# A change to a kernel

A Trainium2 kernel in Tile. Each change is traced through the code before it is run; then its result is given, and at the end why.

## The inputs

From the reference program:

~~~python
D_MODEL = 2048
BATCH = 1
SEQ = 256
DEPTH = 2
N_A_LAYERS = DEPTH // 2
N_B_LAYERS = DEPTH - N_A_LAYERS
NSA_HEADS = 16
NSA_KV_HEADS = 4
NSA_GROUP = NSA_HEADS // NSA_KV_HEADS
NSA_HEAD_DIM = D_MODEL // NSA_HEADS
CMP_BLOCK = 32
CMP_STRIDE = 16
CMP_HIDDEN = 4 * NSA_HEAD_DIM
SEL_BLOCK = 64
SEL_TOPK = 16
WINDOW = 512
FORCE_SCORE = 1.0e4
NSA_IN_COLS = NSA_HEADS * NSA_HEAD_DIM + 6 * NSA_KV_HEADS * NSA_HEAD_DIM + 3 * NSA_HEADS
DIFF_HEADS = 16
DIFF_KV_HEADS = 4
DIFF_GROUP = DIFF_HEADS // DIFF_KV_HEADS
DIFF_HEAD_DIM = D_MODEL // (2 * DIFF_HEADS)
DIFF_KV_COLS = DIFF_KV_HEADS * 2 * DIFF_HEAD_DIM * 2
D_FF = 4 * D_MODEL
ROPE_THETA = 500000.0
ROPE_FRACTION = 4
Q_BLOCK = 128
NORM_EPS = 1e-6
kernel_name = "yoco_nsa_diffattn_hybrid"
_drawn_inputs = setup_inputs
def setup_inputs(seed: int = 0) -> dict:
    key = jax.random.key(seed)
    ks = jax.random.split(key, 20)
    f32 = jnp.float32
    nrm = lambda k, shape, s: jax.random.normal(k, shape, f32) * s
    dk, d = NSA_HEAD_DIM, DIFF_HEAD_DIM
    return {
        "x": nrm(ks[0], (BATCH, SEQ, D_MODEL), 1.0),
        "attn_norm_g": 1.0 + nrm(ks[1], (DEPTH, D_MODEL), 0.02),
        "mlp_norm_g": 1.0 + nrm(ks[2], (DEPTH, D_MODEL), 0.02),
        "final_norm_g": 1.0 + nrm(ks[3], (D_MODEL,), 0.02),
        "nsa_w_in": nrm(ks[4], (N_A_LAYERS, D_MODEL, NSA_IN_COLS), D_MODEL ** -0.5),
        "nsa_cmp_pos": nrm(ks[5], (N_A_LAYERS, 2, CMP_BLOCK, dk), 0.1),
        "nsa_cmp_w1": nrm(ks[6], (N_A_LAYERS, 2, CMP_BLOCK * dk, CMP_HIDDEN), (CMP_BLOCK * dk) ** -0.5),
        "nsa_cmp_w2": nrm(ks[7], (N_A_LAYERS, 2, CMP_HIDDEN, dk), CMP_HIDDEN ** -0.5),
        "nsa_w_out": nrm(ks[8], (N_A_LAYERS, D_MODEL, D_MODEL), D_MODEL ** -0.5),
        "kv_norm_g": 1.0 + nrm(ks[9], (D_MODEL,), 0.02),
        "kv_w_shared": nrm(ks[10], (D_MODEL, DIFF_KV_COLS), D_MODEL ** -0.5),
        "diff_w_q": nrm(ks[11], (N_B_LAYERS, D_MODEL, 2 * DIFF_HEADS * d), D_MODEL ** -0.5),
        "diff_lambda": nrm(ks[12], (N_B_LAYERS, 4, d), 0.1),
        "diff_subln_g": 1.0 + nrm(ks[13], (N_B_LAYERS, 2 * d), 0.02),
        "diff_w_out": nrm(ks[14], (N_B_LAYERS, DIFF_HEADS * 2 * d, D_MODEL), D_MODEL ** -0.5),
        "mlp_w_up": nrm(ks[15], (DEPTH, D_MODEL, D_FF), D_MODEL ** -0.5),
        "mlp_w_down": nrm(ks[16], (DEPTH, D_FF, D_MODEL), D_FF ** -0.5),
    }
def setup_inputs(seed=0):
    import zlib
    import numpy as np
    out = dict(_drawn_inputs(seed))
    spreads = {}
    factors = {'attn_norm_g': 6.256, 'final_norm_g': 2.935, 'kv_norm_g': 6.159, 'diff_subln_g': 7.152}
    for name, (base, spread) in spreads.items():
        noise = np.random.default_rng([zlib.crc32(name.encode()), seed]).standard_normal(out[name].shape)
        drawn = base * np.exp(spread * noise) if base else spread * noise
        out[name] = __import__('jax').numpy.asarray(drawn.astype(out[name].dtype))
    for name, factor in factors.items():
        out[name] = (out[name] * factor).astype(out[name].dtype)
    return out
~~~

## The kernel

This version passes the check below.

~~~python
import heapq
import math
from contextlib import ExitStack
import concourse.bass as bass
import concourse.tile as tile
from concourse import mybir
from concourse._compat import with_exitstack
F32 = mybir.dt.float32
F32R = mybir.dt.float32r
AF = mybir.ActivationFunctionType
ALU = mybir.AluOpType
AX = mybir.AxisListType
P = 128
S = 256
D = 2048
NH = 16
DFF = 8192
EPS = 1e-6
NEG = -3.0e38
FLOOR = -1.0e38
WAIT_A = (2.0, 12.5, 4.0, 1.5, 7.0)
WAIT_B = (1.0, 8.5, 5.0, 5.5, 9.0, 7.0)
LAMBDA_INIT = 0.8 - 0.6 * math.exp(-0.3 * 1)
@with_exitstack
def kernel_body(
    ctx: ExitStack,
    tc: tile.TileContext,
    x_in: bass.AP,
    attn_norm_g: bass.AP,
    mlp_norm_g: bass.AP,
    final_norm_g: bass.AP,
    nsa_w_in: bass.AP,
    nsa_cmp_pos: bass.AP,
    nsa_cmp_w1: bass.AP,
    nsa_cmp_w2: bass.AP,
    nsa_w_out: bass.AP,
    kv_norm_g: bass.AP,
    kv_w_shared: bass.AP,
    diff_w_q: bass.AP,
    diff_lambda: bass.AP,
    diff_subln_g: bass.AP,
    diff_w_out: bass.AP,
    mlp_w_up: bass.AP,
    mlp_w_down: bass.AP,
    consts: bass.AP,
    out: bass.AP,
):
    nc = tc.nc
    cp = ctx.enter_context(tc.tile_pool(name="cp", bufs=1))
    sm = ctx.enter_context(tc.tile_pool(name="sm", bufs=2))
    sb = ctx.enter_context(tc.tile_pool(name="sb", bufs=2))
    pp = ctx.enter_context(tc.tile_pool(name="pp", bufs=2, space=bass.MemoryType.PSUM))
    uid = [0]
    def name(s):
        uid[0] += 1
        return f"{s}_{uid[0]}"
    BUFS = dict(raw=4, wh=4, wl=4, big=4, kv=4, q=3, qth=2, qtl=2, sa=2, sbt=2,
                psh=1, psl=1, pwh=1, pwl=1,
                ss=2, rs=2, rb=1, nrs=1, mx=3, den=3, sq=2)
    SMALL = ("ss", "rs", "nrs", "mx", "den", "sq")
    def T(shape, tag, dt=F32):
        return (sm if tag in SMALL else sb).tile(shape, dt, tag=tag, name=name(tag), bufs=BUFS[tag])
    PB = dict(acc=4, tp=4)
    def PT(tag):
        return pp.tile([P, 512], F32, tag=tag, name=name(tag), bufs=PB[tag])
    clock = [0.0]
    tasks = []
    seq = [0]
    class Task:
        def __init__(self, gen):
            self.gen = gen
            self.done = False
    def put(task, delay):
        seq[0] += 1
        heapq.heappush(tasks, (clock[0] + delay, seq[0], task))
    def spawn(gen, delay=0.0):
        task = Task(gen)
        put(task, delay)
        return task
    def step():
        _, _, task = heapq.heappop(tasks)
        try:
            put(task, next(task.gen))
        except StopIteration:
            task.done = True
    def tick():
        if tasks and tasks[0][0] <= clock[0]:
            step()
    def drain(*todo):
        for task in todo:
            while not task.done:
                clock[0] = max(clock[0], tasks[0][0])
                step()
    class Slots:
        def __init__(self, n):
            self.n = n
        def take(self):
            while self.n == 0:
                yield 0.3
            self.n -= 1
        def give(self):
            self.n += 1
    s_q, s_s, s_p, s_o = Slots(2), Slots(2), Slots(1), Slots(1)
    def mm(o, l, r, start, stop, shared=False):
        nc.tensor.matmul(o, lhsT=l, rhs=r, start=start, stop=stop, skip_group_check=shared)
        clock[0] += max(o.shape[-1], 256) / 2400.0
    def transpose(o, i, idn):
        nc.tensor.transpose(o, i, idn)
        clock[0] += 0.11
    def mm3(o, lh, ll, rh, rl, start, stop):
        mm(o, lh, rh, start, False)
        mm(o, lh, rl, False, False)
        mm(o, ll, rh, False, stop)
    def split(h, l, src, scale=None):
        if scale is None:
            nc.scalar.activation(h, src, AF.Copy)
            nc.vector.tensor_tensor(l, src, h.bitcast(F32), ALU.subtract)
        else:
            nc.scalar.activation(h, src, AF.Copy, scale=scale)
            nc.vector.scalar_tensor_tensor(l, src, scale, h.bitcast(F32), ALU.mult, ALU.subtract)
    ctx.enter_context(tc.manual_schedule(engines={mybir.EngineType.PE, mybir.EngineType.SP}))
    cst = cp.tile([P, 640], F32, name="cst")
    ident = cst[:, 0:128]
    cmask = cst[:, 128:384]
    vmask = cst[:, 384:448]
    cm2 = cmask.rearrange("p (a q) -> p a q", a=2)
    cosA = cst[:, 448:512].rearrange("p (t r) -> p t r", t=2)
    sinA = cst[:, 512:576].rearrange("p (t r) -> p t r", t=2)
    cosB = cst[:, 576:608].rearrange("p (t r) -> p t r", t=2)
    sinB = cst[:, 608:640].rearrange("p (t r) -> p t r", t=2)
    grow_a = T([32, P], "psh")
    nc.scalar.dma_start(grow_a, attn_norm_g.rearrange("l (k p) -> (l k) p", p=P))
    nc.scalar.dma_start(ident, consts[:, 0:128])
    x = [cp.tile([P, 2, 512], F32, name=f"x{c}") for c in range(4)]
    xv = x_in[0].rearrange("(t p) c -> p t c", p=P)
    nc.gpsimd.dma_start(cst[:, 128:640], consts[:, 128:640])
    grow = T([P, P], "psl")
    nc.vector.memset(grow, 0.0)
    nc.gpsimd.dma_start(grow[0:32, :], mlp_norm_g.rearrange("l (k p) -> (l k) p", p=P))
    nc.gpsimd.dma_start(grow[32:48, :], kv_norm_g.rearrange("(k p) -> k p", p=P))
    nc.gpsimd.dma_start(grow[48:49, :], diff_subln_g)
    nc.gpsimd.dma_start(grow[64:128, :], nsa_cmp_pos[0].rearrange("j l d -> (j l) d"))
    gates = cp.tile([P, 2, 48], F32, name="gates")
    gcol = cp.tile([P, 32], F32, name="gcol")
    gcol2 = cp.tile([P, P], F32, name="gcol2")
    pcol = gcol2[:, 64:128]
    lnh = cp.tile([P, 2], F32, name="lnh")
    nc.gpsimd.memset(lnh, -0.5)
    warm = cp.tile([P, 2], F32, name="warm")
    nc.scalar.activation(warm, lnh, AF.Exp)
    def g_attn(layer, k):
        return gcol[:, layer * 16 + k:layer * 16 + k + 1]
    def g_mlp(layer, k):
        return gcol2[:, layer * 16 + k:layer * 16 + k + 1]
    def g_kv(k):
        return gcol2[:, 32 + k:33 + k]
    plan = []
    def add_units(w, rows, c0):
        for r in rows:
            plan.append(w[r * 512:(r + 1) * 512, c0:c0 + 512])
    win = nsa_w_in[0]
    for c in (4, 5):
        add_units(win, range(4), c * 512)
    order_c = [(6, 0, 0), (7, 0, 4), (8, 1, 0), (9, 1, 4)]
    for c, j, u0 in order_c:
        for u in range(4):
            add_units(win, [u], c * 512)
            add_units(nsa_cmp_w1[0, j], [u0 + u], 0)
    for c in range(4):
        add_units(win, range(4), c * 512)
    def out_order():
        return ([(0, 0), (1, 0), (0, 1), (1, 1), (2, 0), (2, 1), (3, 0), (3, 1)] + [(2, 2), (3, 2), (0, 2), (1, 2)]
                + [(c, 3) for c in range(4)])
    OUT_FIRST = {(c, 0) for c in range(4)} | {(c, 2) for c in range(4)} | {(2, 3), (3, 3)}
    OUT_LAST = {(c, 1) for c in range(4)} | {(2, 2), (3, 2)} | {(c, 3) for c in range(4)}
    for c, g in out_order():
        add_units(nsa_w_out[0], [g], c * 512)
    def down_order(last):
        if not last:
            return [(c, u) for c in range(4) for u in range(4)]
        return ([(c, u) for c in range(2) for u in range(4)] + [(c, u) for c in (2, 3) for u in range(3)]
                + [(2, 3), (3, 3)])
    def mlp_plan(layer):
        for G in range(4):
            for c in range(4):
                add_units(mlp_w_up[layer], range(4), G * 2048 + c * 512)
            for c, u in down_order(layer == 1 and G == 3):
                add_units(mlp_w_down[layer], [4 * G + u], c * 512)
    mlp_plan(0)
    for c in range(2):
        add_units(kv_w_shared, range(4), c * 512)
    for c in range(4):
        add_units(diff_w_q[0], range(4), c * 512)
    for c, g in out_order():
        add_units(diff_w_out[0], [g], c * 512)
    mlp_plan(1)
    raws = {}
    units = {}
    pos = dict(raw=0, split=0, use=0)
    def issue_raw():
        i = pos["raw"]
        if i >= len(plan):
            return
        pos["raw"] += 1
        hv = []
        for hf in range(2):
            r = T([P, 2, 512], "raw")
            nc.sync.dma_start(r, plan[i][hf * 256:(hf + 1) * 256].rearrange("(k p) c -> p k c", p=P))
            hv.append(r)
        raws[i] = hv
    def issue_split():
        i = pos["split"]
        if i >= len(plan):
            return
        pos["split"] += 1
        us = []
        for r in raws.pop(i):
            h = T([P, 2, 512], "wh", F32R)
            l = T([P, 2, 512], "wl", F32R)
            split(h, l, r)
            us.append((h, l))
        units[i] = us
    def advance():
        with tc.high_priority():
            while pos["raw"] < min(len(plan), pos["use"] + 4):
                issue_raw()
            while pos["split"] < min(len(plan), pos["use"] + 2):
                issue_split()
    def next_unit():
        advance()
        i = pos["use"]
        pos["use"] += 1
        return units.pop(i)
    def unit_mm(us, ps, lhs, start, stop, ts_=(0, 1)):
        for kk in range(4):
            wh, wl = us[kk // 2]
            h, l = lhs(kk)
            for t in ts_:
                ts = slice(t * P, (t + 1) * P)
                mm3(ps[t], h[:, ts], l[:, ts], wh[:, kk % 2, :], wl[:, kk % 2, :],
                    start and kk == 0, stop and kk == 3)
                tick()
    def new_stats():
        return T([P, 2, 4], "ss"), T([P, 2], "rs")
    def stat_tile(ss, c, t):
        junk = T([P, 512], "sa")
        nc.scalar.activation(junk, x[c][:, t, :], AF.Square, accum_out=ss[:, t, c:c + 1])
    def stat_chunk(ss, c):
        for t in range(2):
            stat_tile(ss, c, t)
    def finish_stats(ss, rs):
        nc.vector.tensor_reduce(rs, ss, AX.X, ALU.add)
        nc.vector.tensor_scalar(rs, rs, 1.0 / D, EPS, ALU.mult, ALU.add)
        nc.gpsimd.tensor_tensor(rs, rs, lnh[:, 0:rs.shape[1]], ALU.pow)
    def xt_chunk(c, sets):
        for pr in range(2):
            if pr:
                yield 0.8
            tp = PT("tp")
            for kk in range(2):
                k = pr * 2 + kk
                for t in range(2):
                    transpose(tp[:, kk * 256 + t * P:kk * 256 + (t + 1) * P],
                                        x[c][:, t, k * P:(k + 1) * P], ident)
            for gf, xt in sets:
                for kk in range(2):
                    k = c * 4 + pr * 2 + kk
                    split(xt[k // 8][:, k % 8, 0, :], xt[k // 8][:, k % 8, 1, :],
                          tp[:, kk * 256:(kk + 1) * 256], gf(k))
    def new_xt(early=False):
        if early:
            ts = [T([P, 4224], "big", F32R) for _ in range(2)]
            return [t[:, 120:4216].rearrange("p (k s q) -> p k s q", k=8, s=2) for t in ts]
        return [T([P, 8, 2, S], "big", F32R) for _ in range(2)]
    def rope(dst, src, n, rot, ct, stb):
        h = rot // 2
        sv = src.rearrange("p t (n d) -> p t n d", n=n)
        dv = dst.rearrange("p t (n d) -> p t n d", n=n)
        b = T([P, 2, n, rot], "rb")
        for t in range(2):
            nc.gpsimd.tensor_tensor(b[:, t, :, 0:h], sv[:, t, :, h:rot],
                                    stb[:, t, None, 0:h].to_broadcast([P, n, h]), ALU.mult)
            nc.gpsimd.tensor_tensor(b[:, t, :, h:rot], sv[:, t, :, 0:h],
                                    stb[:, t, None, h:rot].to_broadcast([P, n, h]), ALU.mult)
        rv = dv[:, :, :, 0:rot]
        nc.gpsimd.tensor_tensor(rv, sv[:, :, :, 0:rot], ct[:, :, None, :].to_broadcast([P, 2, n, rot]), ALU.mult)
        nc.gpsimd.tensor_tensor(rv, rv, b, ALU.add)
    def evac_tok(ps, rs):
        o = T([P, 2, 512], "q")
        for t in range(2):
            nc.scalar.activation(o[:, t, :], ps[t], AF.Copy, scale=rs[:, t:t + 1])
        return o
    def transpose_k(src, th, tl):
        for pr in range(2):
            if pr:
                yield 0.8
            tp = PT("tp")
            for hh in range(2):
                for t in range(2):
                    h = pr * 2 + hh
                    transpose(tp[:, hh * 256 + t * P:hh * 256 + (t + 1) * P],
                              src[:, t, h * P:(h + 1) * P], ident)
            hs = slice(2 * pr, 2 * pr + 2)
            split(th[:, hs], tl[:, hs], tp.rearrange("p (h t q) -> p h t q", h=2, t=2))
    def split_v(ps, rs, vh, vl):
        for t in range(2):
            split(vh[:, t, :], vl[:, t, :], ps[t], rs[:, t:t + 1])
    def new_kv(*shape):
        return T([P, *shape], "kv", F32R)
    with tc.high_priority():
        for c in range(4):
            if c == 0:
                for t in range(2):
                    nc.sync.dma_start(x[c][:, t, :], xv[:, t, c * 512:(c + 1) * 512])
            else:
                nc.sync.dma_start(x[c], xv[:, :, c * 512:(c + 1) * 512])
            if c < 2:
                issue_raw()
    tp = PT("tp")
    transpose(tp[:, 0:32], grow_a, ident[0:32, 0:32])
    nc.vector.tensor_copy(gcol, tp[:, 0:32])
    gsub = cp.tile([P, 1], F32, name="gsub")
    def late_columns():
        tp = PT("tp")
        transpose(tp[:, 0:128], grow, ident)
        nc.vector.tensor_copy(gcol2, tp[:, 0:128])
        nc.vector.tensor_scalar(gsub, gcol2[:, 48:49], 1.0 - LAMBDA_INIT, None, ALU.mult)
        yield 0.0
    ss, rs = new_stats()
    xt = new_xt()
    xts = [spawn(xt_chunk(c, [(lambda k: g_attn(0, k), xt)]), 5.5 * c - 2.0) for c in range(4)]
    drain(xts[0])
    nrs = T([P, 2], "nrs")
    spawn(late_columns(), 10.0)
    gw = T([P, 16, 48], "q")
    def xlhs(h, l, base):
        return lambda kk: (h[:, base + kk, :], l[:, base + kk, :])
    def xtlhs(xt, base):
        return lambda kk: (xt[(base + kk) // 8][:, (base + kk) % 8, 0, :], xt[(base + kk) // 8][:, (base + kk) % 8, 1, :])
    def proj(xt, between=None, before=None):
        ps = [PT("acc"), PT("acc")]
        for u in range(4):
            if before is not None:
                drain(before[u])
                tick()
            unit_mm(next_unit(), ps, xtlhs(xt, 4 * u), u == 0, u == 3)
            if between is not None:
                between(u)
        return ps
    def make_X(tok, X, j):
        yield 2.0
        ya = [T([P, 16, 4, 15], "q") for _ in range(2)]
        for pr in range(2):
            if pr:
                yield 1.5
            tp = PT("tp")
            for hh in range(2):
                for t in range(2):
                    h = pr * 2 + hh
                    transpose(tp[:, hh * 256 + t * P:hh * 256 + (t + 1) * P],
                                        tok[:, t, h * P:(h + 1) * P], ident)
            tv = tp.rearrange("p (h q) -> p h q", h=2)
            for a in range(2):
                src = tv[:, :, 16 * a:16 * a + 240].rearrange("p h (n b) -> p b h n", b=16)
                pb = pcol[:, j * 32 + 16 * a:j * 32 + 16 * a + 16]
                nc.vector.tensor_tensor(ya[a][:, :, 2 * pr:2 * pr + 2, :], src,
                                        pb[:, :, None, None].to_broadcast([P, 16, 2, 15]), ALU.add)
        for a in range(2):
            split(X[:, 16 * a:16 * a + 16, 0:60], X[:, 16 * a:16 * a + 16, 60:120],
                  ya[a].rearrange("p b h n -> p b (h n)"))
    def load_gw():
        nc.sync.dma_start(gw, win[:, 5120:5168].rearrange("(k p) c -> p k c", p=P))
        yield 0.0
    spawn(load_gw(), 8.0)
    X, tX = [], []
    for j in range(2):
        ps = proj(xt, before=None if j else xts)
        if j == 0:
            for c in range(4):
                stat_chunk(ss, c)
            finish_stats(ss, rs)
            nc.vector.tensor_scalar(nrs, rs, -1.0, None, ALU.mult)
        tok = evac_tok(ps, rs)
        X.append(T([P, 32, 120], "big", F32R))
        tX.append(spawn(make_X(tok, X[j], j)))
    gwp = [T([P, 8, 96], tag, F32R) for tag in ("wh", "wl")]
    for i in range(2):
        split(gwp[i][:, :, 0:48], gwp[i][:, :, 48:96], gw[:, 8 * i:8 * i + 8, :])
    def make_gates():
        ps = PT("tp")
        for k in range(16):
            w = gwp[k // 8][:, k % 8, :]
            mm(ps[0:96, 0:256], w, xt[k // 8][:, k % 8, 0, :], k == 0, False)
            mm(ps[0:96, 0:256], w, xt[k // 8][:, k % 8, 1, :], False, k == 15)
        z = T([96, 256], "psh")
        nc.scalar.activation(z, ps[0:96, 0:256], AF.Copy)
        yield 1.0
        tp = PT("tp")
        for t in range(2):
            transpose(tp[:, t * 96:(t + 1) * 96], z[:, t * P:(t + 1) * P], ident[0:96, 0:96])
        tv = tp[:, 0:192].rearrange("p (t c) -> p t c", t=2)
        nc.scalar.activation(gates, tv[:, :, 48:96], AF.Copy)
        nc.vector.tensor_tensor(gates, gates, tv[:, :, 0:48], ALU.add)
        for t in range(2):
            nc.scalar.activation(gates[:, t, :], gates[:, t, :], AF.Exp, scale=nrs[:, t:t + 1])
        nc.vector.tensor_scalar(gates, gates, 1.0, None, ALU.add)
        nc.vector.reciprocal(gates, gates)
        gc = gates.rearrange("p t (h b) -> p t h b", b=3)[:, :, :, 0]
        nc.vector.tensor_scalar(gc, gc, 4.0, None, ALU.mult)
    tG = spawn(make_gates())
    drain(tG)
    w2t = T([P, 2, 4, P], "q")
    w2 = [w2t[:, j] for j in range(2)]
    for j in range(2):
        nc.gpsimd.dma_start(w2[j], nsa_cmp_w2[0, j].rearrange("(k p) d -> p k d", p=P))
    kch = cp.tile([P, P], F32R, name="kch")
    kcl = cp.tile([P, P], F32R, name="kcl")
    vcs = cp.tile([P, 4, P], F32R, name="vcs")
    def cmp_units(j, cps, first):
        def f(u):
            drain(tX[j])
            us = next_unit()
            for kk in range(4):
                l = first * 4 + u * 4 + kk
                wh, wl = us[kk // 2]
                mm(cps[0:120, :], X[j][:, l, :], wh[:, kk % 2, :], l == 0, False)
                mm(cps[0:120, :], X[j][:, l, :], wl[:, kk % 2, :], False, l == 31)
                tick()
        return f
    def compress_tail(cps, j):
        hs = T([120, 512], "sa")
        nc.scalar.activation(hs, cps[0:120, :], AF.Copy)
        yield 1.5
        tp = PT("tp")
        for k in range(4):
            transpose(tp[:, k * 120:(k + 1) * 120], hs[:, k * P:(k + 1) * P],
                                ident[0:120, 0:120])
        tv = tp[:, 0:480].rearrange("p (k c) -> p k c", k=4)
        u = T([P, 4, 60], "pwh")
        v = T([P, 4, 60], "pwl")
        nc.scalar.activation(v, tv[:, :, 60:120], AF.Copy)
        nc.vector.tensor_tensor(u, tv[:, :, 0:60], v, ALU.add)
        nc.gpsimd.tensor_tensor(v, u, u, ALU.mult)
        nc.vector.tensor_scalar(v, v, 0.044715, 1.0, ALU.mult, ALU.add)
        nc.gpsimd.tensor_tensor(v, v, u, ALU.mult)
        nc.scalar.activation(v, v, AF.Tanh, scale=math.sqrt(2.0 / math.pi))
        nc.vector.tensor_scalar(v, v, 1.0, None, ALU.add)
        gel = T([P, 4, 4, 32], "psh")
        nc.vector.memset(gel, 0.0)
        nc.gpsimd.tensor_tensor(gel.rearrange("p k h n -> p (k h) n")[:, :, 0:15],
                                u.rearrange("p k (h n) -> p (k h) n", n=15),
                                v.rearrange("p k (h n) -> p (k h) n", n=15), ALU.mult)
        gvs = []
        if j == 1:
            for h, tag in enumerate(("sa", "sa", "psl", "pwh")):
                gv = T([P, 4, 4, 32], tag)
                nc.gpsimd.tensor_copy(gv, gel[:, :, h, None, :].to_broadcast([P, 4, 4, 32]))
                gvs.append(gv)
        yield 10.0 if j == 0 else 16.0
        if j == 0:
            tp = PT("tp")
            for k in range(4):
                mm(tp[:, 0:128], w2[0][:, k, :], gel[:, k].rearrange("p h n -> p (h n)"), k == 0, k == 3)
            split(kch, kcl, tp[:, 0:128], half)
        else:
            tp = PT("tp")
            for h in range(4):
                gv = gvs[h]
                for k in range(4):
                    mm(tp[:, h * P:(h + 1) * P], gv[:, k].rearrange("p r n -> p (r n)"),
                       w2[1][:, k, :], k == 0, k == 3)
            vf = vcs.rearrange("p h d -> p (h d)")
            nc.scalar.activation(vf, tp, AF.Copy, scale=half)
            for r in (slice(32, 64), slice(96, 128)):
                nc.vector.scalar_tensor_tensor(vf[r], tp[r], half[r], vf[r].bitcast(F32), ALU.mult, ALU.subtract)
    half = cp.tile([P, 1], F32, name="half")
    nc.gpsimd.memset(half, 0.5)
    def project_k(ps, th, tl):
        t_ = evac_tok(ps, rs)
        rope(t_, t_, 4, 32, cosA, sinA)
        yield 6.0
        yield from transpose_k(t_, th, tl)
    ready = []
    kkh, kkl = new_kv(4, 4, P), new_kv(4, 4, P)
    vvh, vvl = new_kv(2, 2, 512), new_kv(2, 2, 512)
    for j in range(2):
        cps = PT("acc")
        ps = proj(xt, cmp_units(j, cps, 0))
        ready.append(spawn(project_k(ps, kkh[:, :, j::2, :], kkl[:, :, j::2, :])))
        tick()
        ps = proj(xt, cmp_units(j, cps, 4))
        split_v(ps, rs, vvh[:, j], vvl[:, j])
        ready.append(spawn(compress_tail(cps, j)))
        tick()
    oth, otl = T([P, 16, 256], "big", F32R), T([P, 16, 256], "big", F32R)
    scA = 128 ** -0.5
    def nsa_head(hd, qr, qo):
        g, i = hd // 4, hd % 4
        yield from s_q.take()
        tp = PT("tp")
        for s_, src in ((0, qr), (2, qo)):
            for t in range(2):
                transpose(tp[:, (s_ + t) * P:(s_ + t + 1) * P], src[:, t, i * P:(i + 1) * P], ident)
        qh = T([P, 4, P], "qth", F32R)
        ql = T([P, 4, P], "qtl", F32R)
        split(qh.rearrange("p a q -> p (a q)"), ql.rearrange("p a q -> p (a q)"), tp)
        yield WAIT_A[0]
        yield from s_s.take()
        A = PT("tp")
        mm3(A, qh[:, 3, :], ql[:, 3, :], kkh[:, g], kkl[:, g], True, True)
        B = PT("tp")
        mm3(B[:, 0:256], qh[:, 2, :], ql[:, 2, :], kkh[:, g, 0:2], kkl[:, g, 0:2], True, True)
        n = slice(g * 32, (g + 1) * 32)
        mm3(B[:, 256:288], qh[:, 0, :], ql[:, 0, :], kch[:, n], kcl[:, n], True, True)
        mm3(B[:, 288:320], qh[:, 1, :], ql[:, 1, :], kch[:, n], kcl[:, n], True, True)
        s_q.give()
        sA = T([P, 512], "sa")
        sB = T([P, 576], "sbt")
        sc = sB[:, 256:512].rearrange("p (t r n) -> p t r n", t=2, r=4)
        mx = T([P, 6], "mx")
        den = T([P, 6], "den")
        sv = sA.rearrange("p (a q) -> p a q", a=4)
        Av = A.rearrange("p (a q) -> p a q", a=4)
        spec = [
            (1, sB[:, 0:128], B[:, 0:128], cmask[:, 128:256], 1),
            (2, sB[:, 128:256], B[:, 128:256], cmask[:, 128:256], 2),
            (0, sB[:, 512:544], B[:, 256:288], vmask[:, 0:32], 0),
            (3, sB[:, 544:576], B[:, 288:320], vmask[:, 32:64], 0),
            (4, sv[:, 0::2, :], Av[:, 0::2, :], cm2, 1),
            (5, sv[:, 1::2, :], Av[:, 1::2, :], cm2, 2),
        ]
        for ix, so, si, mk, _ in spec:
            nc.vector.tensor_tensor_reduce(so, si, mk, 1.0, FLOOR, ALU.add, ALU.max, mx[:, ix:ix + 1])
        nc.vector.tensor_scalar(mx, mx, -scA, None, ALU.mult)
        es = []
        for ix, so, si, mk, br in spec:
            if br == 0:
                so, eo = so[:, None, :].to_broadcast([P, 4, 32]), sc[:, ix // 3]
            else:
                eo = so
            es.append((ix, eo))
            nc.scalar.activation(eo, so, AF.Exp, bias=mx[:, ix:ix + 1], scale=scA, accum_out=den[:, ix:ix + 1])
        nc.vector.tensor_scalar(den, den, 1e-30, None, ALU.max)
        nc.vector.reciprocal(den, den)
        dv = den.rearrange("p (t b) -> p t b", t=2)
        nc.vector.tensor_tensor(dv, dv, gates[:, :, hd * 3:hd * 3 + 3], ALU.mult)
        for ix, eo in es:
            nc.vector.tensor_scalar(eo, eo, den[:, ix:ix + 1], None, ALU.mult)
        yield WAIT_A[1]
        yield from s_p.take()
        pts = []
        for br, srcs in enumerate((
            (sB[:, 0:128], sA[:, 0:128], sB[:, 256:384], sB[:, 384:512]),
            (sB[:, 128:256], sA[:, 128:256], sA[:, 384:512], sA[:, 256:384]),
        )):
            tp = PT("tp")
            for s_, src in enumerate(srcs):
                transpose(tp[:, s_ * P:(s_ + 1) * P], src, ident)
            ph = T([P, 512], ("psh", "pwh")[br], F32R)
            pl = T([P, 512], ("psl", "pwl")[br], F32R)
            if br == 0:
                nc.scalar.activation(ph, tp, AF.Copy)
                nc.vector.tensor_tensor(pl[:, 0:256], tp[:, 0:256], ph[:, 0:256].bitcast(F32), ALU.subtract)
                lo = ph[64:128, 256:512]
                nc.vector.tensor_tensor(lo, tp[64:128, 256:512], lo.bitcast(F32), ALU.subtract)
            else:
                split(ph, pl, tp)
            pts.append((ph, pl))
        s_s.give()
        yield WAIT_A[2]
        o = PT("tp")
        ds = slice(g * P, (g + 1) * P)
        (ph, pl), (wph, wpl) = pts
        mm3(o[:, 0:256], vvh[:, 0, 0, ds], vvl[:, 0, 0, ds], ph[:, 0:256], pl[:, 0:256], True, False)
        mm(o[:, 0:256], vcs[:, g, :], ph[:, 256:512], False, False)
        mm3(o[:, 0:256], vvh[:, 1, 0, ds], vvl[:, 1, 0, ds], wph[:, 0:256], wpl[:, 0:256], False, False)
        mm3(o[:, 128:256], vvh[:, 1, 1, ds], vvl[:, 1, 1, ds], wph[:, 256:384], wpl[:, 256:384], False, False)
        mm3(o[:, 128:256], vvh[:, 0, 1, ds], vvl[:, 0, 1, ds], wph[:, 384:512], wpl[:, 384:512], False, True)
        s_p.give()
        split(oth[:, hd, :], otl[:, hd, :], o[:, 0:256])
    line = []
    def heads(fn, g, space, *args):
        while len(line) < 4 * g:
            yield 0.5
        for i in range(4):
            line.append(spawn(fn(g * 4 + i, *args)))
            yield space
    for g in range(4):
        ps = proj(xt)
        qr = evac_tok(ps, rs)
        qo = T([P, 2, 512], "q")
        for t in range(2):
            nc.scalar.activation(qo[:, t].rearrange("p (n d) -> p n d", d=128)[:, :, 32:128],
                                 ps[t].rearrange("p (n d) -> p n d", d=128)[:, :, 32:128],
                                 AF.Copy, scale=rs[:, t:t + 1])
        rope(qo, qr, 4, 32, cosA, sinA)
        if g == 0:
            drain(*ready)
        spawn(heads(nsa_head, g, WAIT_A[3], qr, qo), WAIT_A[4])
    def out_proj(oth, otl, sets, ss):
        done = []
        pss = {}
        for c, g in out_order():
            while len(line) < 4 * g + 4:
                clock[0] = max(clock[0], tasks[0][0])
                step()
            drain(*line[4 * g:4 * g + 4])
            if (c, g) in OUT_FIRST:
                pss[c] = [PT("acc"), PT("acc")]
            ps = pss[c]
            unit_mm(next_unit(), ps, xlhs(oth, otl, 4 * g), (c, g) in OUT_FIRST, (c, g) in OUT_LAST)
            if (c, g) in OUT_LAST:
                for t in range(2):
                    nc.vector.tensor_tensor(x[c][:, t, :], x[c][:, t, :], ps[t], ALU.add)
            if g == 3:
                done.append(spawn(xt_chunk(c, sets()), 3.5))
                stat_chunk(ss, c)
        line.clear()
        return done
    def up_unit(us, ps, xt, k0):
        for pair in range(2):
            for kk in range(4):
                wh, wl = us[kk // 2]
                k = k0 + kk
                both = xt[k // 8][:, k % 8].rearrange("p s q -> p (s q)")
                for b in (2 * pair, 2 * pair + 1):
                    bs = slice(b * P, (b + 1) * P)
                    mm(ps[b], wh[:, kk % 2, bs], both, k == 0, False)
                    mm(ps[b][:, 0:S], wl[:, kk % 2, bs], both[:, 0:S], False, k == 15)
                tick()
    def mlp(layer, xt, rs, last_hook, before):
        r2 = T([P, 2], "nrs")
        nc.vector.tensor_tensor(r2, rs, rs, ALU.mult)
        for G in range(4):
            hid = []
            for c in range(4):
                ps = [PT("acc" if c % 2 == 0 else "tp") for _ in range(4)]
                for u in range(4):
                    if G == 0 and c == 0:
                        drain(before[u])
                        tick()
                    up_unit(next_unit(), ps, xt, 4 * u)
                r = T([P, 4, S], "q")
                h = new_kv(2, 4, S)
                for b in range(4):
                    nc.scalar.activation(r[:, b, :], ps[b][:, S:2 * S], AF.Copy)
                    nc.vector.tensor_tensor(r[:, b, :], r[:, b, :], ps[b][:, 0:S], ALU.add)
                    nc.vector.scalar_tensor_tensor(r[:, b, :], r[:, b, :], 0.0, r[:, b, :], ALU.max, ALU.mult)
                    split(h[:, 0, b, :], h[:, 1, b, :], r[:, b, :])
                hid.append(h)
            def residual(c, t):
                nc.vector.scalar_tensor_tensor(x[c][:, t, :], pss[c][t], r2[:, t:t + 1], x[c][:, t, :],
                                               ALU.mult, ALU.add)
            pss = {}
            final = layer == 1 and G == 3
            kept = {}
            for c, u in down_order(final):
                if u == 0:
                    tag = "tp" if c >= 2 and G < 3 else "acc"
                    pss[c] = [PT(tag), PT(tag)]
                lhs = xlhs(hid[u][:, 0], hid[u][:, 1], 0)
                if final and c >= 2 and u == 3:
                    kept[c] = (next_unit(), lhs)
                    continue
                unit_mm(next_unit(), pss[c], lhs, u == 0, u == 3)
                if u == 3:
                    for t in range(2):
                        residual(c, t)
                    if G == 3:
                        last_hook(c)
            if final:
                for t in range(2):
                    for c in (2, 3):
                        unit_mm(kept[c][0], pss[c], kept[c][1], False, True, (t,))
                        residual(c, t)
                        stat_tile(ssf, c, t)
                    finish_tile(t)
    ss, rs2 = new_stats()
    box = {}
    def sets_mlp(layer):
        def f():
            if "xt" not in box:
                box["xt"] = new_xt(True)
            return [(lambda k: g_mlp(layer, k), box["xt"])]
        return f
    done = out_proj(oth, otl, sets_mlp(0), ss)
    finish_stats(ss, rs2)
    mxt = box.pop("xt")
    ssd, rsd = new_stats()
    def hook0(c):
        if "kv" not in box:
            box["kv"] = new_xt()
            box["dq"] = new_xt()
        xts.append(spawn(xt_chunk(c, [(g_kv, box["kv"]), (lambda k: g_attn(1, k), box["dq"])]), 3.5))
        stat_chunk(ssd, c)
    xts = []
    mlp(0, mxt, rs2, hook0, done)
    finish_stats(ssd, rsd)
    lamt = T([P, 256], "sbt")
    nc.gpsimd.dma_start(lamt, diff_lambda.rearrange("b f d -> b (f d)").to_broadcast([P, 256]))
    lv = lamt.rearrange("p (a b d) -> p a b d", a=2, b=2)
    lp = T([P, 2, 64], "pwl")
    nc.vector.tensor_tensor(lp, lv[:, :, 0, :], lv[:, :, 1, :], ALU.mult)
    lam2 = cp.tile([P, 2], F32, name="lam2")
    nlam = cp.tile([P, 1], F32, name="nlam")
    nc.vector.tensor_reduce(lam2, lp, AX.X, ALU.add)
    nc.scalar.activation(lam2, lam2, AF.Exp)
    nc.vector.tensor_tensor(nlam, lam2[:, 1:2], lam2[:, 0:1], ALU.subtract)
    nc.vector.tensor_scalar(nlam, nlam, -LAMBDA_INIT, None, ALU.add)
    kxt, dxt = box.pop("kv"), box.pop("dq")
    ps = proj(kxt, before=xts)
    t_ = evac_tok(ps, rsd)
    rope(t_, t_, 8, 16, cosB, sinB)
    dkh, dkl, dv = new_kv(4, 4, P), new_kv(4, 4, P), new_kv(2, 4, 2, P)
    for d in (dkh, dkl):
        for cc in range(2):
            r = slice(64 - cc * 64, 128 - cc * 64)
            nc.gpsimd.memset(d[r, :, cc::2, :].bitcast(F32), 0.0)
    def diff_keys():
        for pr in range(2):
            if pr:
                yield 0.8
            tp = PT("tp")
            for hh in range(2):
                for t in range(2):
                    h = pr * 2 + hh
                    transpose(tp[:, hh * 256 + t * P:hh * 256 + (t + 1) * P],
                              t_[:, t, h * P:(h + 1) * P], ident)
            hs = slice(2 * pr, 2 * pr + 2)
            tv = tp.rearrange("p (h t q) -> p h t q", h=2, t=2)
            for cc in range(2):
                r = slice(cc * 64, cc * 64 + 64)
                split(dkh[r, hs, cc::2, :], dkl[r, hs, cc::2, :], tv[r])
    ready = [spawn(diff_keys(), 6.0)]
    ps = proj(kxt)
    for t in range(2):
        split(dv[:, t, :, 0, :], dv[:, t, :, 1, :], ps[t].rearrange("p (g d) -> p g d", g=4), rsd[:, t:t + 1])
    oth, otl = T([P, 16, 256], "big", F32R), T([P, 16, 256], "big", F32R)
    scB = 64 ** -0.5
    def diff_head(hd, qr):
        g, i = hd // 4, hd % 4
        yield from s_q.take()
        tp = PT("tp")
        for t in range(2):
            transpose(tp[:, t * P:(t + 1) * P], qr[:, t, i * P:(i + 1) * P], ident)
        qh = T([P, 2, P], "qth", F32R)
        ql = T([P, 2, P], "qtl", F32R)
        split(qh.rearrange("p a q -> p (a q)"), ql.rearrange("p a q -> p (a q)"), tp[:, 0:256])
        yield WAIT_B[0]
        yield from s_s.take()
        A, B = PT("tp"), PT("tp")
        mm3(A, qh[:, 1, :], ql[:, 1, :], dkh[:, g], dkl[:, g], True, True)
        mm3(B[:, 0:256], qh[:, 0, :], ql[:, 0, :], dkh[:, g, 0:2], dkl[:, g, 0:2], True, True)
        s_q.give()
        sA, sB = T([P, 4, P], "sa"), T([P, 2, P], "sbt")
        Av, Bv = A.rearrange("p (a q) -> p a q", a=4), B[:, 0:256].rearrange("p (a q) -> p a q", a=2)
        mx = T([P, 4], "mx")
        den = T([P, 4], "den")
        spec = [
            (2, sA[:, 0::2], Av[:, 0::2], cm2),
            (3, sA[:, 1::2], Av[:, 1::2], cm2),
            (0, sB[:, 0], Bv[:, 0], cm2[:, 1]),
            (1, sB[:, 1], Bv[:, 1], cm2[:, 1]),
        ]
        for ix, so, si, mk in spec:
            nc.vector.tensor_tensor_reduce(so, si, mk, 1.0, FLOOR, ALU.add, ALU.max, mx[:, ix:ix + 1])
        nc.vector.tensor_scalar(mx, mx, -scB, None, ALU.mult)
        for ix, so, si, mk in spec:
            nc.scalar.activation(so, so, AF.Exp, bias=mx[:, ix:ix + 1], scale=scB, accum_out=den[:, ix:ix + 1])
        nc.vector.tensor_scalar(den, den, 1e-30, None, ALU.max)
        nc.vector.reciprocal(den, den)
        dn = den.rearrange("p (t c) -> p t c", c=2)
        nc.vector.tensor_scalar(dn[:, :, 1], dn[:, :, 1], nlam, None, ALU.mult)
        for e0, e1, t in ((sA[:, 0::2], sA[:, 1::2], 1), (sB[:, 0], sB[:, 1], 0)):
            nc.vector.tensor_scalar(e1, e1, den[:, t * 2 + 1:t * 2 + 2], None, ALU.mult)
            nc.vector.scalar_tensor_tensor(e0, e0, den[:, t * 2:t * 2 + 1], e1, ALU.mult, ALU.add)
        yield WAIT_B[1]
        yield from s_p.take()
        tp = PT("tp")
        for s_, src in enumerate((sB[:, 0], sA[:, 0], sA[:, 2])):
            transpose(tp[:, s_ * P:(s_ + 1) * P], src, ident)
        ph = T([P, 384], "psh", F32R)
        pl = T([P, 384], "psl", F32R)
        split(ph, pl, tp[:, 0:384])
        s_s.give()
        yield WAIT_B[2]
        yield from s_o.take()
        o = PT("tp")
        for t, blocks in ((0, ((0, 0),)), (1, ((1, 0), (2, 1)))):
            for n, (s_, kt) in enumerate(blocks):
                a = slice(s_ * P, (s_ + 1) * P)
                mm(o[:, t * 256:t * 256 + 256], ph[:, a], dv[:, kt, g].rearrange("p s d -> p (s d)"), n == 0, False)
                mm(o[:, t * 256:t * 256 + P], pl[:, a], dv[:, kt, g, 0, :], False, n == len(blocks) - 1)
        s_p.give()
        ov_ = o.rearrange("p (t s d) -> p t s d", t=2, s=2)
        sq = T([P, 2], "sq")
        junk = T([P, 2, P], "pwh")
        ob = T([P, 2, P], "pwl")
        nc.scalar.activation(ob, ov_[:, :, 1, :], AF.Copy)
        nc.vector.tensor_tensor(ob, ob, ov_[:, :, 0, :], ALU.add)
        for t in range(2):
            nc.scalar.activation(junk[:, t, :], ob[:, t, :], AF.Square, accum_out=sq[:, t:t + 1])
        nc.vector.tensor_scalar(sq, sq, 1.0 / 128, EPS, ALU.mult, ALU.add)
        nc.gpsimd.tensor_tensor(sq, sq, lnh, ALU.pow)
        for t in range(2):
            nc.vector.tensor_scalar(ob[:, t, :], ob[:, t, :], sq[:, t:t + 1], None, ALU.mult)
        yield WAIT_B[3]
        tp = PT("tp")
        for t in range(2):
            transpose(tp[:, t * P:(t + 1) * P], ob[:, t, :], ident)
        s_o.give()
        split(oth[:, hd, :], otl[:, hd, :], tp[:, 0:256], gsub)
    for g in range(4):
        ps = proj(dxt)
        qr = evac_tok(ps, rsd)
        rope(qr, qr, 8, 16, cosB, sinB)
        if g == 0:
            drain(*ready)
        spawn(heads(diff_head, g, WAIT_B[4], qr), WAIT_B[5])
    ss, rs3 = new_stats()
    done = out_proj(oth, otl, sets_mlp(1), ss)
    finish_stats(ss, rs3)
    mxt = box.pop("xt")
    ssf, rsf = new_stats()
    fg = T([P, D], "big")
    nc.gpsimd.dma_start(fg, final_norm_g.rearrange("(o c) -> o c", o=1).to_broadcast([P, D]))
    xg = T([P, 2, D], "big")
    ov = out[0].rearrange("(t p) c -> t p c", p=P)
    def hookf(c):
        cs = slice(c * 512, (c + 1) * 512)
        stat_chunk(ssf, c)
        for t in range(2):
            nc.gpsimd.tensor_tensor(xg[:, t, cs], x[c][:, t, :], fg[:, cs], ALU.mult)
    def finish_tile(t):
        r = rsf[:, t:t + 1]
        finish_stats(ssf[:, t:t + 1, :], r)
        for c in range(2):
            cs = slice(c * 512, (c + 1) * 512)
            nc.scalar.activation(xg[:, t, cs], xg[:, t, cs], AF.Copy, scale=r)
        nc.sync.dma_start(ov[t, :, 0:1024], xg[:, t, 0:1024])
        for c in (2, 3):
            cs = slice(c * 512, (c + 1) * 512)
            nc.vector.scalar_tensor_tensor(xg[:, t, cs], x[c][:, t, :], r, fg[:, cs], ALU.mult, ALU.mult)
        nc.sync.dma_start(ov[t, :, 1024:2048], xg[:, t, 1024:2048])
    mlp(1, mxt, rs3, hookf, done)
_INS = ['x', 'attn_norm_g', 'mlp_norm_g', 'final_norm_g', 'nsa_w_in', 'nsa_cmp_pos', 'nsa_cmp_w1',
        'nsa_cmp_w2', 'nsa_w_out', 'kv_norm_g', 'kv_w_shared', 'diff_w_q', 'diff_lambda',
        'diff_subln_g', 'diff_w_out', 'mlp_w_up', 'mlp_w_down']
_OUTS = [((1, 256, 2048), 'float32')]
def _consts():
    import numpy as np
    c = np.zeros((128, 640), np.float32)
    p = np.arange(128)
    c[:, 0:128] = np.eye(128, dtype=np.float32)
    c[:, 256:384] = np.where(p[None, :] <= p[:, None], 0.0, NEG)
    n = np.arange(32)
    for t in range(2):
        ok = (n[None, :] < 15) & (16 * n[None, :] + 31 <= (t * 128 + p)[:, None])
        c[:, 384 + 32 * t:416 + 32 * t] = np.where(ok, 0.0, NEG)
    def tables(head_dim, o):
        rot = head_dim // 4
        h = rot // 2
        e = (np.arange(0, rot, 2, dtype=np.float32) / np.float32(rot)).astype(np.float32)
        inv = (np.float32(1.0) / np.power(np.float32(500000.0), e)).astype(np.float32)
        ang = np.arange(S, dtype=np.float32)[:, None] * inv[None, :]
        cos, sin = np.cos(ang).astype(np.float32), np.sin(ang).astype(np.float32)
        for t in range(2):
            r = slice(t * 128, (t + 1) * 128)
            c[:, o + t * rot:o + t * rot + h] = cos[r]
            c[:, o + t * rot + h:o + (t + 1) * rot] = cos[r]
            b = o + 2 * rot + t * rot
            c[:, b:b + h] = -sin[r]
            c[:, b + h:b + rot] = sin[r]
    tables(128, 448)
    tables(64, 576)
    return c
def kernel(**inputs):
    import numpy as _np
    import concourse.bacc as _bacc
    import concourse.tile as _tile
    from concourse import mybir as _mybir
    from concourse.bass_utils import run_bass_kernel_spmd as _run
    nc = _bacc.Bacc("TRN2", target_bir_lowering=False, num_devices=1)
    arrays, args = {}, []
    given = {name: _np.ascontiguousarray(inputs[name]) for name in _INS}
    given["consts"] = _consts()
    for name, a in given.items():
        arrays[f"in_{name}_dram"] = a
        args.append(nc.dram_tensor(f"in_{name}_dram", a.shape, _mybir.dt.from_np(a.dtype), kind="ExternalInput").ap())
    for i, (shape, dtype) in enumerate(_OUTS):
        dt = _mybir.dt.from_np(_np.dtype(dtype))
        args.append(nc.dram_tensor(f"out_{i}_dram", shape, dt, kind="ExternalOutput").ap())
    with _tile.TileContext(nc) as tc:
        kernel_body(tc, *args)
    r = _run(nc, [arrays], core_ids=[0])
    got = tuple(r.results[0][f"out_{i}_dram"] for i in range(len(_OUTS)))
    return got[0]
~~~

## The check

Each version is built for the chip and then run in the instruction-level simulator with its race detector on. The run must end, and the outputs must be finite and agree with the reference within bounds. A version can fail by a data race, a semaphore race, a deadlock, NaN or inf, wrong values, a read of memory that it has not written, or a refusal by the build. The simulator fills memory that was never written with NaN and refuses most reads of bytes that still belong to an earlier tile. Tile gives a tile its slot at its first write; tiles of one tag take their slots in the order in which the code first writes them, while other ready work may be reordered; a deadlock over slots is found when the kernel is built.

## Change 1, to the kernel above

~~~diff
--- before.py
+++ after.py
@@ -18,7 +18,7 @@
 EPS = 1e-6
 NEG = -3.0e38
 FLOOR = -1.0e38
-WAIT_A = (2.0, 12.5, 4.0, 1.5, 7.0)
+WAIT_A = (4.0, 11.0, 4.5, 9.2, 8.0)
 WAIT_B = (1.0, 8.5, 5.0, 5.5, 9.0, 7.0)
 LAMBDA_INIT = 0.8 - 0.6 * math.exp(-0.3 * 1)
 @with_exitstack
@@ -129,11 +129,10 @@
     cosB = cst[:, 576:608].rearrange("p (t r) -> p t r", t=2)
     sinB = cst[:, 608:640].rearrange("p (t r) -> p t r", t=2)
     grow_a = T([32, P], "psh")
+    nc.scalar.dma_start(ident, consts[:, 0:128])
     nc.scalar.dma_start(grow_a, attn_norm_g.rearrange("l (k p) -> (l k) p", p=P))
-    nc.scalar.dma_start(ident, consts[:, 0:128])
     x = [cp.tile([P, 2, 512], F32, name=f"x{c}") for c in range(4)]
     xv = x_in[0].rearrange("(t p) c -> p t c", p=P)
-    nc.gpsimd.dma_start(cst[:, 128:640], consts[:, 128:640])
     grow = T([P, P], "psl")
     nc.vector.memset(grow, 0.0)
     nc.gpsimd.dma_start(grow[0:32, :], mlp_norm_g.rearrange("l (k p) -> (l k) p", p=P))
@@ -205,7 +204,14 @@
         hv = []
         for hf in range(2):
             r = T([P, 2, 512], "raw")
-            nc.sync.dma_start(r, plan[i][hf * 256:(hf + 1) * 256].rearrange("(k p) c -> p k c", p=P))
+            src = plan[i][hf * 256:(hf + 1) * 256].rearrange("(k p) c -> p k c", p=P)
+            if i == 0:
+                for k in range(2):
+                    nc.sync.dma_start(r[:, k, :], src[:, k, :])
+                    if hf == k == 0:
+                        nc.sync.dma_start(x[0][:, :, 256:512], xv[:, :, 256:512])
+            else:
+                nc.sync.dma_start(r, src)
             hv.append(r)
         raws[i] = hv
     def issue_split():
@@ -217,7 +223,11 @@
         for r in raws.pop(i):
             h = T([P, 2, 512], "wh", F32R)
             l = T([P, 2, 512], "wl", F32R)
-            split(h, l, r)
+            if i == 0:
+                for k in range(2):
+                    split(h[:, k, :], l[:, k, :], r[:, k, :])
+            else:
+                split(h, l, r)
             us.append((h, l))
         units[i] = us
     def advance():
@@ -307,11 +317,15 @@
             split(vh[:, t, :], vl[:, t, :], ps[t], rs[:, t:t + 1])
     def new_kv(*shape):
         return T([P, *shape], "kv", F32R)
+    idle = T([P, 512], "q", F32R)
+    nc.vector.memset(idle.bitcast(F32), 0.0)
+    tp = PT("tp")
+    for i in range(8):
+        nc.tensor.matmul(tp, lhsT=idle[:, 0:128], rhs=idle, start=i == 0, stop=i == 7)
     with tc.high_priority():
         for c in range(4):
             if c == 0:
-                for t in range(2):
-                    nc.sync.dma_start(x[c][:, t, :], xv[:, t, c * 512:(c + 1) * 512])
+                nc.sync.dma_start(x[0][:, :, 0:256], xv[:, :, 0:256])
             else:
                 nc.sync.dma_start(x[c], xv[:, :, c * 512:(c + 1) * 512])
             if c < 2:
@@ -329,7 +343,9 @@
     ss, rs = new_stats()
     xt = new_xt()
     xts = [spawn(xt_chunk(c, [(lambda k: g_attn(0, k), xt)]), 5.5 * c - 2.0) for c in range(4)]
-    drain(xts[0])
+    with tc.high_priority():
+        drain(xts[0])
+    nc.gpsimd.tensor_copy(ss.rearrange("p t c -> p (t c)"), xt[0][:, 3, 1, 0:8].bitcast(F32))
     nrs = T([P, 2], "nrs")
     spawn(late_columns(), 10.0)
     gw = T([P, 16, 48], "q")
@@ -368,10 +384,14 @@
         for a in range(2):
             split(X[:, 16 * a:16 * a + 16, 0:60], X[:, 16 * a:16 * a + 16, 60:120],
                   ya[a].rearrange("p b h n -> p b (h n)"))
+    def load_tables():
+        nc.sync.dma_start(cst[:, 128:640], consts[:, 128:640])
+        yield 0.0
     def load_gw():
         nc.sync.dma_start(gw, win[:, 5120:5168].rearrange("(k p) c -> p k c", p=P))
         yield 0.0
     spawn(load_gw(), 8.0)
+    spawn(load_tables(), 30.0)
     X, tX = [], []
     for j in range(2):
         ps = proj(xt, before=None if j else xts)
~~~

### Trace

1. The hunks in order.
   - `WAIT_A` becomes (4.0, 11.0, 4.5, 9.2, 8.0). This moves where the head steps fall in the PE stream.
   - `ident` is loaded before `grow_a`, and the GpSimd load of `cst[:, 128:640]` is removed.
   - `issue_raw` cuts unit 0 into four DMAs and loads `x[0][:, :, 256:512]` between them.
   - `issue_split` cuts unit 0 by `k`.
   - `idle` is added (tag `q`, 2 KiB), with eight matmuls into a `tp` bank.
   - `x[0]` columns 0:256 are loaded in the prologue.
   - `drain(xts[0])` runs at high priority, and a GpSimd copy into `ss` follows it.
   - `load_tables` is spawned with a delay of 30.

2. `ident` and `grow_a`. The first transpose reads both, and both DMAs are still written above it. They write different tiles, so Tile's waits cover either order. Closed.

3. Is `x[0]` complete? At `c == 0` the prologue writes `x[0][:, :, 0:256]`, then `issue_raw()` runs with `i = 0`. `hf == k == 0` holds once, so 256:512 is written once. Both halves precede the first `xt_chunk` in the code. `x` and `xv` exist before the call.

4. Raw and split pieces. For `i = 0`, `hf` is 0 and 1 and `k` is 0 and 1, so all four [P, 512] pieces of two tiles are written. Units 0 and 1 take four `raw` slots of 4. The split writes `h[:, 0]`, `h[:, 1]` and likewise `l`. `unit_mm` reads `wh[:, kk % 2, :]`, all of it written. Closed.

5. `idle`. The memset fills 512 columns through an F32 view. `dkh` is zeroed through the same view and then feeds F32R matmuls. The stationary operand is 128 columns, the moving operand 512, and the output is one 2 KiB bank. `start` is at `i == 0` and `stop` at `i == 7`. The Trainium skill's PSUM page says that `first_mm` clears the bits of that bank, so the later `tp` user, which also starts its own group, is unaffected. PE is in manual order, so the bank is released before later tiles need it.

6. Does `idle` starve tag `q`? Its slot is 2 KiB against a 4 KiB maximum, so space does not grow. First writes run `idle`, `gw`, `tok`, `ya[0]`, `ya[1]`. The matmuls that free `idle` stand before everything else on PE, so three slots serve the rest as before. `ya[1]` can wait for `tok`, whose last transposes need no `ya`. Closed.

7. The new `ss` copy. Source `xt[0][:, 3, 1, 0:8]` is [P, 8] and the destination view is [P, 8]. Chunk 0 with `pr = 1`, `kk = 1` writes `k = 3`, `s = 1`, and the drain has emitted it. Both operands are in SBUF, legal for GpSimd. All eight columns are then replaced by `accum_out=ss[:, t, c:c + 1]` for four `c` and two `t`. Could the old value be added in? `new_stats` elsewhere leaves `ss` unwritten before the same `accum_out`, which the check would refuse if it were read. Closed.

8. Does the table load precede its first reader? One `proj` is 4·4·2·3 = 96 matmuls of 512/2400 = 0.213, or 20.5 of clock. Two projections stand between the spawn and the compress loop, so at least 41 passes. A due task is taken at one of the 32 ticks of each projection. The first reader is `rope` in `project_k`, spawned after a third projection. The masks are read later still, in `nsa_head`. `pcol` lives in `gcol2`, not `cst`. SP waits ahead of this DMA are raw-slot waits on earlier splits, so no cycle forms. Closed with more than 30 units of clock to spare.

9. High priority on `drain(xts[0])`. It changes ready order only. The splits still depend on `gcol` and on the transposes, and `tp` first writes stay in PE order. Closed.

10. Spacing of 9.2 against three `q` slots. Group g holds `qr` and `qo` until its fourth head's transposes. The next group's `qr` takes slot three and its `qo` waits. Its `acc` pair cannot be released until `qo` is written. Does PE need that pair before the fourth head?
    - Groups 0 and 1: `proj(g+2)` uses the other two `acc` banks. From the spawn of group 0's `heads` as zero, heads start near 8, 18, 28 and 40. `proj(1)` ends near 25 and `proj(2)` near 59. Head 3's transposes come near 41, before `proj(3)` begins. No cycle.
    - Overtaking: head 4 is spawned only after head 3 is in `line`. At that point `s_q` is free, so head 3 transposes first.

11. The end of the phase. `proj(3)` ends near 98, with heads 8 and 9 transposed and head 10 due. `out_proj` takes two `acc` banks for (0, 0). Then (1, 0) needs the pair of `proj(3)`, which waits for `qo` of group 3, which waits for head 11's transposes.
    - (0, 0) has 24 matmuls and 8 ticks, 5.1 of its own clock. Inside it fall head 9's scores (1.6), head 10's transposes (0.44), head 6's output (1.39), head 7's eight transposes (0.88) and head 10's scores (1.6). It ends near 109.
    - Head 11 is spawned about 9.2 after head 10, near 107 to 108, and transposes at the next tick or so.
    - The two positions lie within one or two ticks of each other. If (1, 0) is emitted first, PE waits on a bank whose release needs a later PE instruction, and the build would report deadlock. A hand count with 0.64 per tick does not settle the side.

12. Head tags with the other waits. `s_q` 2 matches `qth`/`qtl` 2, `s_s` 2 matches `sa`/`sbt` 2, and `s_p` 1 matches `psh`/`psl`. These counters bind every wait value. `tp` holds transient tiles only, evacuated by ACT and DVE without needing later PE work.

13. Weighing. The data movement, table load, warm-up matmuls and `ss` copy all close. Values do not depend on `WAIT_A`. The one open risk is step 11, a slot cycle through `q` and `acc` at `out_proj` (1, 0), possible but not shown certain. The riskiest new access for correctness is the late table write, closed by the 41 of clock before `project_k`. The forecast leans to a pass, with deadlock as the alternative.

Verdict before the run: it passes the check (chance of passing: 64 in 100).

### Result

The version deadlocked.

~~~text
DeadlockException: Deadlock detected!
Tile q_587_2986 (needed by I-2987, InstActivation from kernel.py::613) is waiting for a slot of tag 'q' of pool 'sb' (bufs=3); all of that tag's slots are held by q_494_2504, q_495_2507, q_586_2983.
Tile wh_626_3178 (needed by I-3180, InstActivation from kernel.py::116) is waiting for a slot of tag 'wh' of pool 'sb' (bufs=4); all of that tag's slots are held by wh_595_3004, wh_597_3008, wh_619_3126, wh_621_3130.
Tile acc_615_3120 (needed by I-3134, InstMatmult from kernel.py::105) is waiting for a slot of tag 'acc' of pool 'pp' (bufs=4); all of that tag's slots are held by acc_497_2517, acc_498_2518, acc_591_2998, acc_592_2999.
Tile raw_624_3174 (needed by I-3175, InstDMACopy from kernel.py::214) is waiting for a slot of tag 'raw' of pool 'sb' (bufs=4); all of that tag's slots are held by raw_593_3000, raw_594_3002, raw_617_3122, raw_618_3124.
If the tiles on a line above must be live at the same time, raise bufs= for their tag or give some of them another tag.
  line 913, in kernel: with _tile.TileContext(nc) as tc:
~~~

## Trying a fix

Step 11 found this. `q_587` is group 3's `qo`; `q_494`, `q_495` are group 2's pair. `acc_615` of (1, 0) waits on `acc_497`, `acc_498` of `proj(3)`. Spacing 9.2 left head 11 too late; (1, 0) must follow its transposes.

~~~diff
--- before.py
+++ after.py
@@ -525,4 +525,5 @@
         ql = T([P, 4, P], "qtl", F32R)
         split(qh.rearrange("p a q -> p (a q)"), ql.rearrange("p a q -> p (a q)"), tp)
+        begun.append(hd)
         yield WAIT_A[0]
         yield from s_s.take()
@@ -600,4 +601,5 @@
         split(oth[:, hd, :], otl[:, hd, :], o[:, 0:256])
     line = []
+    begun = []
     def heads(fn, g, space, *args):
         while len(line) < 4 * g:
@@ -622,5 +624,5 @@
         pss = {}
         for c, g in out_order():
-            while len(line) < 4 * g + 4:
+            while len(line) < 4 * g + 4 or ((c, g) != (0, 0) and 11 not in begun):
                 clock[0] = max(clock[0], tasks[0][0])
                 step()
~~~

Head 11's transposes now precede (1, 0) on PE, so group 2's `q` slots free, `qo` of group 3 is written and the `proj(3)` banks release. Stepping heads needs only `tp`, never `acc`, and no tile is added. The second `out_proj` finds 11 already in `begun`. Remaining risks are head 12 overtaking head 11, unlikely while `s_q` has a free slot, and a fault later in the run that the deadlock hid. Chance of passing: 82 in 100.

The patched version passed the check.

The pass confirms the cause. The patch cures the fault: `11 not in begun` makes a line enforce what `WAIT_A` left to modelled time, and the whole change stays. It rules out only the order with (1, 0) before head 11's transposes, which three `q` slots and four `acc` banks cannot serve. A stepped head also takes SBUF tags such as `qth` and `sa`; `tp` is its only PSUM tag. `proj(3)` still relies on modelled time for head 3's transposes, as (0, 0) does for head 7's; the same guard would fit there. The patched version was not run on a chip.

## Why change 1 failed

Step 11 and the try name the cycle rightly. The rule is that PE, under `tc.manual_schedule`, follows code order, so a matmul waiting for a bank must not precede the PE instruction on which that bank's release depends. It comes from the code and the message. Before the change, delay 7.0 and spacing 1.5 put the transposes early enough in modelled time; no line enforced it.

On a chip. The build stops while the instructions are being ordered, so no program exists and nothing reaches a chip.

The trace in hindsight. Step 11 found the exact cycle, then left it at "A hand count with 0.64 per tick does not settle the side", and step 13 leaned to a pass. It placed head 11 near 107 to 108 and the end of (0, 0) near 109 without running the heap.

It also charged head 10's scores (1.6) inside (0, 0). The ids from 599 to 614 leave 16 names, which fit 6 + 3 + 1 + 6 for head 9's scores, head 10's transposes, head 6's output and head 7's probabilities. Head 10's scores would add six, so likely the unit ended earlier than assumed.

Step 11 also put the two positions "within one or two ticks of each other", and the ids speak against that. Only one name, 623, stands between unit (1, 0)'s last `wl` (622) and the next unit's `raw_624`. That fits one head output, while a head's transposes take three names. The missing transposes were therefore likely emitted neither in (0, 0) nor in (1, 0), a margin of at least the eight ticks of a whole unit.

The times in step 10 are estimates, but their projection lengths are plausible. One head costs 0.44 + 1.6 + 0.88 + 1.39 = 4.31 of clock, and takes 16 names. The ids from 499 to 585 leave 87 names in `proj(3)`, 24 of them for its four units; the other 63 are nearly four heads, about 17 of clock. With the projection's own 20.5 that makes about 37.5, close to the 39 between the trace's 59 and 98. Running `put`, `step` and `tick` with the printed costs would have given the order. In the failing version no printed line forces head 11 before (1, 0), so a margin estimated at one or two ticks gave no ground to lean to a pass.

To carry over. When a change moves tasks in a kernel whose PE order comes from a modelled clock, run the clock to the phase's end. Check that each PE instruction on which a slot's release depends is emitted before the PE instruction that waits for that slot, through other tags too, as `acc` waited here through `q`. Where no line enforces that order and a hand count leaves a tick or two, the case stays open until the clock is run.
